# A change to a kernel

A Trainium2 kernel in Tile. Each change is traced through the code before it is run; then its result is given, and at the end why.

## The inputs

From the reference program:

~~~python
D_MODEL = 1024
BATCH = 1
SEQ = 2048
DEPTH = 1
ATTN_HEADS = 4
ATTN_HEAD_DIM = 64
ATTN_V_DIM = 2 * ATTN_HEAD_DIM
ATTN_WIDTH = ATTN_HEADS * ATTN_V_DIM
QK_COLS = ATTN_HEADS * 2 * ATTN_HEAD_DIM
Q_BLOCK = 128
CONV_CHANNELS = D_MODEL // 2
CONV_WIDTH = 31
N_BRANCHES = 2
IN_COLS = 2 * QK_COLS + ATTN_WIDTH + 2 * CONV_CHANNELS + N_BRANCHES * D_MODEL
N_GROUPS = 4
EXPERTS_PER_GROUP = 8
N_EXPERTS = N_GROUPS * EXPERTS_PER_GROUP
EXPERT_FF = D_MODEL // 2
TOP_K = 2
MOE_BLOCK = 128
PLE_DIM = 256
EPS = 1e-6
kernel_name = "hybrid_diffattn_conformer_hmoe_block"
~~~

The reference program's inputs, by name, type and shape:

~~~text
x: float32 [1, 2048, 1024]
p: float32 [1, 1, 2048, 256]
norm_mix: float32 [1, 1024]
w_in: float32 [1, 1024, 4608]
b_conv_in: float32 [1, 1024]
b_gate: float32 [1, 2048]
q_norm: float32 [1, 2, 64]
k_norm: float32 [1, 2, 64]
lambda_q1: float32 [1, 64]
lambda_k1: float32 [1, 64]
lambda_q2: float32 [1, 64]
lambda_k2: float32 [1, 64]
subln: float32 [1, 128]
w_attn_out: float32 [1, 512, 1024]
conv_w: float32 [1, 31, 512]
conv_b: float32 [1, 512]
conv_ln_g: float32 [1, 512]
conv_ln_b: float32 [1, 512]
w_conv_out: float32 [1, 512, 1024]
b_conv_out: float32 [1, 1024]
w_o: float32 [1, 1024, 1024]
norm_ffn: float32 [1, 1024]
w_router_group: float32 [1, 1024, 4]
b_router_group: float32 [1, 4]
w_router_expert: float32 [1, 1024, 32]
b_router_expert: float32 [1, 32]
w1: float32 [1, 32, 1024, 512]
w3: float32 [1, 32, 1024, 512]
w2: float32 [1, 32, 512, 1024]
norm_ple: float32 [1, 1024]
w_ple_gate: float32 [1, 1024, 1024]
b_ple_gate: float32 [1, 1024]
w_ple_proj: float32 [1, 256, 1024]
~~~

## The kernel

This version passes the check below. Parts that the changes do not touch are left out, as marked.

~~~python
import math
from contextlib import ExitStack
import numpy as np
import concourse.bass as bass
import concourse.tile as tile
from concourse import mybir
F32 = mybir.dt.float32
F32R = mybir.dt.float32r
BF16 = mybir.dt.bfloat16
I32 = mybir.dt.int32
AF = mybir.ActivationFunctionType
ALU = mybir.AluOpType
AX = mybir.AxisListType
PSUM = bass.MemoryType.PSUM
DRAM = bass.MemoryType.DRAM
P = 128
S = 2048
D = 1024
NT = S // P
NK = D // P
H = 4
HD = 64
# ... lines 23 to 26 left out
NE = 32
NG = 4
EPG = 8
FF = 512
HALF = 1024
HT = HALF // P
NBLK = S // P
GATES_LATE = 12
PR_BUFS = 11
QK_AFTER = 10
LN_AFTER = (4, 9)
LOGITS_AFTER = 2
# ... lines 39 to 58 stand in the diff
    ("g_mix", 8), ("b_ca", 4), ("b_cg", 4), ("b_gate", 16), ("qg", 1), ("kg", 1), ("subln", 1),
    ("conv_w", 4 * CW), ("conv_b", 4), ("ln_g", 4), ("ln_b", 4), ("b_co", 8), ("g_ffn", 8),
):
    PV[_n] = (_o, _o + _w)
    _o += _w
NPV = _o
def f32(ap):
# ... lines 66 to 73 stand in the diff
        self.stop = stop
    def split(self, hi, lo, x, lo_eng=None):
        nc = self.nc
        nc.scalar.activation(hi, x, AF.Copy)
        (lo_eng or nc.vector).tensor_tensor(lo, x, f32(hi), ALU.subtract)
    def mm3(self, ps, lh, ll, rh, rl, start, stop):
        nc = self.nc
        nc.tensor.matmul(ps, lh, rh, start=start, stop=False)
        nc.tensor.matmul(ps, lh, rl, start=False, stop=False)
        nc.tensor.matmul(ps, ll, rh, start=False, stop=stop)
# ... lines 84 to 86 left out
    def build(self):
        tc, nc = self.tc, self.nc
        with ExitStack() as ctx:
            cp = ctx.enter_context(tc.tile_pool(name="const", bufs=1, reuse_waits="tile"))
            self.dr = ctx.enter_context(tc.tile_pool(name="scratch", bufs=1, space=DRAM, reuse_waits="tile"))
            self.consts(cp)
            dr = self.dr
            self.QH = dr.tile([H, P, S], F32R, name="QH")
            self.QL = dr.tile([H, P, S], F32R, name="QL")
            self.KH = dr.tile([H, P, S], F32R, name="KH")
            self.KL = dr.tile([H, P, S], F32R, name="KL")
            self.V = dr.tile([H, P, NT, 2, P], F32R, name="V")
            self.G = dr.tile([16, P, S], F32, name="G")
            self.AT = dr.tile([4, P, S], F32, name="AT")
            self.HD = dr.tile([S, D], F32, name="HD")
            self.T = dr.tile([S + PADS, D], F32, name="T")
            self.PJ = dr.tile([S // 2, D], F32, name="PJ")
            self.Y = dr.tile([2 * (S + PADS), D], F32, name="Y")
            self.ctx = ctx
            self.CT = dr.tile([4, P, S], F32, name="CT")
            with ExitStack() as uctx:
                self.up = uctx.enter_context(tc.tile_pool(name="u", bufs=1, reuse_waits="tile"))
                self.mix()
                self.attn()
            for st in ("keep", "merge", "moe", "ple"):
                if self.stop == st:
                    break
                getattr(self, st)()
    def keep(self):
        cp = self.ctx.enter_context(self.tc.tile_pool(name="keep", bufs=1, reuse_waits="tile"))
        self.gl = cp.tile([P, NT, NG], F32, name="gl")
        self.nc.vector.memset(self.base, 0.0)
# ... lines 119 to 124 stand in the diff
        cst = cp.tile([P, 4, P], F32, name="cst")
        self.pvt = cp.tile([P, NPV], F32, name="pvt")
        self.bc = cp.tile([P, 36 + 4 * HD], F32, name="bc")
        self.tokm = cp.tile([P, 2 * NT + 1], F32, name="tokm")
        self.maskb = cp.tile([P, P], BF16, name="maskb")
        self.identb = cp.tile([P, P], BF16, name="identb")
        self.trib = cp.tile([P, P], BF16, name="trib")
        self.ident = cst[:, 0, :]
# ... lines 133 to 137 left out
        self.onesb = cp.tile([P, P], BF16, name="onesb")
        nc.vector.memset(self.onesb, 1.0)
        self.st = cp.tile([P, H, NT], F32, name="st")
        self.neglam = cp.tile([P, 1], F32, name="neglam")
        self.s0 = cp.tile([P, H, NT], F32, name="s0")
        self.ones1 = cp.tile([P, 1], F32, name="ones1")
        nc.vector.memset(self.ones1, 1.0)
        self.eps = cp.tile([P, 1], F32, name="eps")
        nc.vector.memset(self.eps, EPS)
        self.qg8 = cp.tile([P, 1], F32, name="qg8")
        nc.scalar.activation(self.neglam, self.ones1, AF.Sqrt)
        def late():
            nc.sync.dma_start(cst, A["cst"])
            nc.sync.dma_start(self.pvt, A["pv"])
# ... lines 152 to 155 left out
            nc.gpsimd.dma_start(self.bc, A["bc"])
            nc.gpsimd.dma_start(self.tokm, A["tokm"])
        self.late_consts = late
    def rstd(self, pool, ss, shape, n, tag, bufs=None):
# ... lines 160 to 164 left out
    def mix(self):
        tc, nc, A = self.tc, self.nc, self.A
        with ExitStack() as ctx:
            sp = ctx.enter_context(tc.tile_pool(name="sp", bufs=2, reuse_waits="tile"))
            cvp = ctx.enter_context(tc.tile_pool(name="cv", bufs=1, reuse_waits="tile"))
            wp = ctx.enter_context(tc.tile_pool(name="w", bufs=4, reuse_waits="tile"))
            px = ctx.enter_context(tc.tile_pool(name="px", bufs=4, space=PSUM, reuse_waits="tile"))
            pp = ctx.enter_context(tc.tile_pool(name="pp", bufs=4, space=PSUM, reuse_waits="tile"))
# ... lines 173 to 176 left out
            def gate_weights(j):
                tiles = [wp.tile([P, 4, 384], dt, name=n, tag=n, bufs=b) for n, dt, b in (("wraw", F32, 2), ("wh", F32R, 4), ("wl", F32R, 4))]
                return self.gate_weights(j, [t.rearrange("p a b -> p (a b)")[:, :1024] for t in tiles])
            def weights(src, cols, parts=(0, 1), lo_eng=None):
                hs, ls = [], []
                for q in parts:
                    raw = wp.tile([P, 4, 384], F32, name="wraw", tag="wraw", bufs=2)[:, :, :cols]
                    nc.sync.dma_start(raw, src[q])
                    wh = wp.tile([P, 4, 384], F32R, name="wh", tag="wh")[:, :, :cols]
                    wl = wp.tile([P, 4, 384], F32R, name="wl", tag="wl")[:, :, :cols]
                    self.split(wh, wl, raw, lo_eng)
                    hs += [wh[:, i, :] for i in range(4)]
                    ls += [wl[:, i, :] for i in range(4)]
                return hs, ls
            steps = [("u", 0, 0), ("u", 0, 1)]
            for hf in range(2):
# ... lines 193 to 195 left out
                if hf == 0:
                    last = [[("gate", hf, j, (n,)) for j in range(ng - 3, ng)] for n in range(2)]
                    gates = gates[:-3] + last[0] + [("u", 1, 0)] + last[1] + [("u", 1, 1)]
# ... lines 199 to 204 left out
            held = {}
            def fetch(st):
                kind, hf, j, _ = st
                if st[:3] not in held:
                    if kind == "head":
                        w = weights(A["wqkv"][j], 384)
                    else:
                        w = gate_weights(j) if kind == "gate" else weights(A["wc"][j], 256)
                    held[st[:3]] = w
                return held[st[:3]]
            u, nu, w, self.taps, self.todo = None, ([[] for _ in range(NK)], [[] for _ in range(NK)]), None, [], []
            for i, st in enumerate(steps):
                if st[0] == "u":
                    raw, also = None, ()
                    if i == 0:
                        co = cvp.tile([P, 4, HALF], F32, name="co", tag="co")
                        raw = [co[:, q, :].rearrange("p (k t) -> p k t", k=2) for q in range(4)]
                        first = []
                        also = [self.late_consts]
                        also += [lambda q=q: first.append(weights(A["wc"][0], 256, (q,), nc.gpsimd)) for q in range(2)]
                    got = self.mix_u(st[1] * HALF, st[2], raw, also)
# ... lines 226 to 232 left out
                t0 = hf * HALF
# ... lines 234 to 239 left out
                nxt = [x for x in steps[i + 1 : i + 3] if x[0] != "u"]
# ... lines 241 to 266 left out
    def after(self, us, f):
# ... lines 268 to 273 left out
        for _, f in due:
# ... lines 275 to 282 left out
    def mix_u(self, t0, n, raw=None, also=()):
        nc, A, sp, px = self.nc, self.A, self.sp, self.px
        uh, ul = ([self.up.tile([P, 512], F32R, name=f"{x}{k}{n}", tag=f"{x}{k}{n}") for k in range(NK)] for x in ("uh", "ul"))
        a = t0 + n * 512
        src = A["xT"].rearrange("(k p) t -> p k t", p=P)
        ss = sp.tile([P, 4], F32, name="ss", tag="ss")
        for t in range(4):
            xt = sp.tile([P, D], F32, name="xt", tag=("qk", "vt")[t % 2])
            nc.sync.dma_start(xt, A["x"][a + t * P : a + (t + 1) * P, :])
            nc.scalar.activation(xt, xt, AF.Square, accum_out=ss[:, t : t + 1])
        xs = []
# ... lines 294 to 302 left out
        R = px.tile([P, 512], F32, name="R", tag="px")
# ... lines 304 to 310 left out
        ps = self.pp.tile([P, 512], F32, name="ps", tag="ps")
# ... lines 312 to 342 left out
    def gate_weights(self, j, tiles, lo_eng=None):
        raw, wh, wl = tiles
# ... lines 345 to 347 left out
    def mix_gate(self, j, t0, w, u, ns=(0, 1)):
# ... lines 349 to 357 left out
        (wh, wl), (uh, ul) = w, u
# ... lines 359 to 363 left out
                ps = self.pp.tile([P, 512], F32, name="ps", tag="ps")[:, :384]
# ... lines 365 to 386 left out
    def mix_qk(self, h, qn, c0):
# ... lines 388 to 394 left out
        for ps, gain, DH, DL in ((tq, self.qg8, self.QH, self.QL), (tk, self.pv("kg"), self.KH, self.KL)):
            hi = sp.tile([P, 512], F32R, name="qhi", tag="qhi")
            lo = sp.tile([P, 512], F32R, name="qlo", tag="qlo")
# ... lines 398 to 401 left out
    def mix_ln(self, co, t0, n):
        nc, gp, px = self.nc, self.gp, self.px
        c = [co[:, j, n * 512 : (n + 1) * 512] for j in range(4)]
        def total(parts):
            acc = gp.tile([P, 512], F32, name="lnacc", tag="lnacc", bufs=2)
            nc.gpsimd.tensor_tensor(acc, parts(0), parts(1), ALU.add)
            for j in (2, 3):
                nc.gpsimd.tensor_tensor(acc, acc, parts(j), ALU.add)
            return acc
# ... lines 411 to 431 left out
    def attn(self):
        tc, nc = self.tc, self.nc
        with ExitStack() as ctx:
            kp = ctx.enter_context(tc.tile_pool(name="kv", bufs=2, reuse_waits="tile"))
            sp = ctx.enter_context(tc.tile_pool(name="asp", bufs=2, reuse_waits="tile"))
            self.pS = ctx.enter_context(tc.tile_pool(name="pS", bufs=ATTN_PSUM[0], space=PSUM, reuse_waits="tile"))
            self.pO = ctx.enter_context(tc.tile_pool(name="pO", bufs=ATTN_PSUM[1], space=PSUM, reuse_waits="tile"))
            self.pT = ctx.enter_context(tc.tile_pool(name="pT", bufs=ATTN_PSUM[2], space=PSUM, reuse_waits="tile"))
            self.pp = ctx.enter_context(tc.tile_pool(name="pG", bufs=ATTN_PSUM[3], space=PSUM, reuse_waits="tile"))
# ... lines 441 to 446 left out
            groups = [(h, g) for h in range(H) for g in range(NT // 2)]
            def probs(h, g):
                if g == 0:
                    self.Kt = []
                    for m in range(2):
                        ms = slice(m * HD, (m + 1) * HD)
# ... lines 453 to 467 left out
            for n, hg in enumerate(groups):
# ... lines 469 to 480 left out
                last = pr
# ... lines 482 to 486 left out
    def attn_probs(self, h, g, Qt, Kt):
# ... lines 488 to 494 left out
        for qi in range(2):
# ... lines 496 to 499 left out
            for m in range(2):
# ... lines 501 to 506 left out
                for c, w in enumerate(ws):
                    n = max(w, 256)
                    last = c == nch - 1
# ... lines 510 to 551 left out
    def attn_out(self, h, g, prs, Vt):
# ... lines 553 to 555 left out
        for b in range(g + 1):
            tp = self.pT.tile([P, 2, 256], F32, name="tp", tag="tp")
            for j in range(2):
                for qi in range(2):
                    kt = 2 * b + j
                    src = prs[qi][kt // 4][0][:, 0, kt % 4 * P : (kt % 4 + 1) * P] if kt <= 2 * g + qi else self.zero
# ... lines 562 to 576 left out
    def merge(self):
        tc, nc, A = self.tc, self.nc, self.A
        with ExitStack() as ctx:
            mp = ctx.enter_context(tc.tile_pool(name="mm", bufs=1, reuse_waits="tile"))
            self.wp = ctx.enter_context(tc.tile_pool(name="mw", bufs=MERGE_W[1], reuse_waits="tile"))
            self.raws = MERGE_W[0]
            sp = ctx.enter_context(tc.tile_pool(name="msp", bufs=2, reuse_waits="tile"))
            pp = ctx.enter_context(tc.tile_pool(name="mpp", bufs=3, space=PSUM, reuse_waits="tile"))
            px = ctx.enter_context(tc.tile_pool(name="mpx", bufs=2, space=PSUM, reuse_waits="tile"))
            pr = ctx.enter_context(tc.tile_pool(name="mpr", bufs=1, space=PSUM, reuse_waits="tile"))
# ... lines 587 to 602 left out
            def branch(src, q, tag):
                hi = mp.tile([P, 2048], F32R, name=tag + "h", tag=tag + "h").rearrange("p (j c) -> p j c", j=4)
                lo = mp.tile([P, 2048], F32R, name=tag + "l", tag=tag + "l").rearrange("p (j c) -> p j c", j=4)
                for j in range(4):
                    raw = sp.tile([P, 512], F32, name="braw", tag="braw", bufs=3)
                    nc.sync.dma_start(raw, src[j, :, q * 512 : (q + 1) * 512])
                    if tag == "ba":
                        R = px.tile([P, 512], F32, name="aR", tag="tps")
# ... lines 611 to 634 left out
            for q in range(4):
# ... lines 636 to 639 left out
                for j in range(NK):
# ... lines 641 to 651 left out
                    wh, wl = (x.rearrange("p (m k c) -> p m k c", m=2, k=4) for x in ready.pop(0))
# ... lines 653 to 666 left out
                for cc in range(4):
# ... lines 668 to 670 left out
                    for t in range(4):
                        ps = pp.tile([P, 512], F32, name="mps", tag="mps")[:, :256]
                        ts = slice(t * P, (t + 1) * P)
                        for k in range(NK):
                            wh, wl = w[k // 4]
# ... lines 676 to 691 left out
    def wait(self, x, after):
        self.tc.add_manual_dep(x.ins, after.ins.name, mybir.DependencyInfo(mybir.DependencyClass.Sync, mybir.DependencyReason.DATA))
# ... lines 694 to 700 left out
    def logits(self, cc, t, hq, lp):
        nc, sp = self.nc, self.sp
        ps = self.px.tile([P, 512], F32, name="tps", tag="tps")
# ... lines 704 to 708 left out
        def products():
            for i in range(4):
                k = cc * 2 + i % 2
                first, last = cc == 0 and t == 0 and i == 0, cc == 3 and t == 2 and i == 3
                nc.tensor.matmul(lp[:, t + i // 2, :], hT[:, i * P : (i + 1) * P], self.wr[:, k, :], start=first, stop=last)
# ... lines 714 to 730 left out
    def route(self, q, L):
        nc, sp = self.nc, self.sp
        V = nc.vector
        n = 0
        def new(*shape, dt=F32):
            nonlocal n
            n += 1
            return sp.tile([P, *shape], dt, name=f"r{n}", tag=f"r{n}", bufs=1)
        def bc(ap, shape, axis):
            return ap.unsqueeze(axis).to_broadcast([P, *shape])
        def first(vals, top, k):
# ... lines 742 to 745 left out
            V.tensor_reduce(i, c, AX.X, ALU.min)
# ... lines 747 to 750 left out
        V.tensor_reduce(gmax, gl, AX.X, ALU.max)
        og = first(gl, gmax, NG)
        V.tensor_tensor(self.gl[:, q * 4 : q * 4 + 4, :], gl, bc(gmax, (4, NG), 2), ALU.subtract)
        es, ev, ev2 = new(4, NG, EPG), new(4, EPG), new(4, EPG)
        V.tensor_tensor(es, el, bc(og, (4, NG, EPG), 3), ALU.mult)
        V.tensor_reduce(ev, es.rearrange("p t g e -> p t e g"), AX.X, ALU.add)
        V.tensor_reduce(m1, ev, AX.X, ALU.max)
        o1 = first(ev, m1, EPG)
        V.scalar_tensor_tensor(ev2, o1, -1e30, ev, ALU.mult, ALU.add)
        V.tensor_reduce(m2, ev2, AX.X, ALU.max)
        o2 = first(ev2, m2, EPG)
        E = []
        for o in (o1, o2):
            e = new(4, NG, EPG)
            V.tensor_tensor(e, bc(og, (4, NG, EPG), 3), bc(o, (4, NG, EPG), 2), ALU.mult)
            E.append(e.rearrange("p t g e -> p t (g e)"))
        Sb = new(4, NE, dt=BF16)
# ... lines 768 to 773 left out
        code = new(4, NE)
        V.tensor_tensor(code, pre[:, :4, :], bc(self.base, (4, NE), 1), ALU.add)
        V.tensor_tensor(self.base, pre[:, 4, :], self.base, ALU.add)
        V.scalar_tensor_tensor(code, code, float(NE), bc(self.iota[:, :NE], (4, NE), 1), ALU.mult, ALU.add)
        ck = new(4, 2)
        for k in range(2):
            tmp = new(4, NE)
            V.tensor_tensor(tmp, E[k], code, ALU.mult)
            V.tensor_reduce(ck[:, :, k], tmp, AX.X, ALU.add)
        ci, mi, bi, mf, bf = (new(4, 2, dt=dt) for dt in (I32, I32, I32, F32, F32))
# ... lines 784 to 790 left out
        for t in range(4):
            for k in range(2):
# ... lines 793 to 795 left out
                ob = sp.tile([P, NBLK * NE], F32R, name="ob", tag="ob")
                V.tensor_scalar(ob, self.rc[:, : NBLK * NE], bf[:, t, k : k + 1], self.tokm[:, i : i + 1], ALU.is_equal, ALU.mult)
                nc.tensor.matmul(self.tab, oh, ob, start=i == 0, stop=i == 2 * NT - 1)
    def pick(self):
        nc, sp = self.nc, self.sp
        V = nc.vector
        N = NBLK * NE
        diag, own32, me = self.rc[:, N : N + P], self.rc[:, N + P : N + P + NE], self.rc[:, N + P + NE : N + P + NE + 1]
        def new(name, *shape, dt=F32):
            return sp.tile([P, *shape], dt, name=name, tag="k" + name, bufs=1)
        tab = sp.tile([P, N], F32, name="tabs", tag="ob")
        V.tensor_copy(tab, self.tab)
        vals, tmp = new("vals", 3), new("tmp", NE)
        V.tensor_copy(vals[:, 0:1], me)
        V.tensor_tensor(tmp, self.base, own32, ALU.mult)
        V.tensor_reduce(vals[:, 1:2], tmp, AX.X, ALU.add)
        row, mine, rank, slot, half = new("row", NE), new("mine", 1), new("rank", 1), new("slot", 1), new("half", 1)
        V.scalar_tensor_tensor(row, self.base, -float(NE), self.iota[:, :NE], ALU.mult, ALU.add)
        V.memset(row[:, :1], -1e6)
        V.tensor_tensor(tmp, row, own32, ALU.mult)
        V.tensor_reduce(mine, tmp, AX.X, ALU.add)
        V.tensor_scalar(tmp, row, mine, None, ALU.is_lt)
        V.tensor_reduce(rank, tmp, AX.X, ALU.add)
        V.tensor_scalar(slot, rank, -4.0, 2.0 * NE - 1, ALU.mult, ALU.add)
        V.tensor_single_scalar(half, rank, NE / 2.0, ALU.is_ge)
        V.tensor_tensor(slot, slot, half, ALU.mult)
        V.scalar_tensor_tensor(slot, rank, 2.0, slot, ALU.mult, ALU.add)
        own, bd = new("own", NE), new("bd", 4, NE)
        V.tensor_scalar(own, self.iota[:, :NE], slot, None, ALU.is_equal)
        V.tensor_tensor(bd, own.unsqueeze(1).to_broadcast([P, 4, NE]), diag.rearrange("p (j s) -> p j s", j=4), ALU.mult)
        nb = new("nb", 1, dt=I32)
        V.tensor_scalar_add(half, vals[:, 1:2], float(P - 1))
        V.tensor_copy(nb, half)
# ... lines 829 to 831 left out
        for g in range(4):
            nc.tensor.transpose(tp[:, g * P : (g + 1) * P], tab[:, g * P : (g + 1) * P], self.ident)
        turned = sp.tile([P, N], F32, name="turned", tag="hT")
        V.tensor_copy(turned, tp)
        dp = self.px.tile([P, N], F32, name="dps", tag="tps")
        for g in range(4):
            nc.tensor.matmul(dp[:, g * P : (g + 1) * P], turned[:, g * P : (g + 1) * P], bd.rearrange("p j s -> p (j s)"), start=g == 0, stop=g == 3)
        free = sp.tile([P, N], F32, name="free", tag="hT")
        V.tensor_scalar(free, dp, 0.0, self.tokm[:, 2 * NT :], ALU.is_ge, ALU.mult)
        V.scalar_tensor_tensor(self.dst, dp, 2.0 * S, free, ALU.add, ALU.add)
        V.tensor_single_scalar(self.idx, self.dst, 1, ALU.arith_shift_right)
# ... lines 843 to 849 stand in the diff
            for k in range(2):
                a = t % 4 * 256 + k * P
                (ph, pl), (wh, wl) = pt[t % 8 // 4], w[k]
                ks, ns = slice(a, a + P), slice(n * 512, (n + 1) * 512)
                self.mm3(ps, ph[:, ks], pl[:, ks], wh[:, ns], wl[:, ns], k == 0, k == 1)
            self.nc.scalar.copy(o[:, n * 512 : (n + 1) * 512], ps)
    def project(self, parts):
        for t, tag in zip(range(0, 8, 2), ("bch", "bcl") * 2):
            o = self.mp.tile([P, 2, D], F32, name="pj", tag=tag)
            for i in range(2):
                self.projected(t + i, parts[2:], parts[:2], self.pp, "mps", o[:, i, :])
            self.nc.gpsimd.dma_start(self.PJ[t * P : (t + 2) * P, :].rearrange("(i p) d -> p i d", p=P), o)
    def moe(self):
        tc, nc, A = self.tc, self.nc, self.A
        ET = mybir.EngineType
        ctx = self.ctx
        self.wp = ctx.enter_context(tc.tile_pool(name="ew", bufs=MOE_W[1], reuse_waits="tile"))
        self.raws = MOE_W[0]
# ... lines 868 to 967 stand in the diff
        return c
    def unit(self, src, lo_eng=None, after=None):
        nc = self.nc
        raw = self.wp.tile([P, 1024], F32, name="eraw", tag="eraw", bufs=self.raws)
        load = nc.sync.dma_start(raw, src)
        if after:
            self.wait(load, after)
        wh = self.wp.tile([P, 1024], F32R, name="ewh", tag="ewh")
        wl = self.wp.tile([P, 1024], F32R, name="ewl", tag="ewl")
        self.split(wh, wl, raw, lo_eng)
        return wh, wl
    def gather(self, idx, xs=None):
        if xs is None:
            xs = self.xp.tile([P, D], F32, name="xs", tag="xs")
        self.gathered = self.nc.gpsimd.indirect_dma_start(
# ... lines 983 to 1009 stand in the diff
        self.nc.tensor.matmul(ps[:FEW], x[:, :FEW], w[1], start=False, stop=False)
        if not start:
            self.nc.tensor.matmul(ps, x, w[0], start=False, stop=stop)
    def total(self, into, ps):
# ... lines 1014 to 1057 stand in the diff
            if few:
# ... lines 1059 to 1094 stand in the diff
        e = self.ep.tile([P, NT, NG + 1], F32, name="we", tag="we", bufs=1)
        den, e2 = self.ep.tile([P, NT], F32, name="den", tag="den", bufs=1), e[:, :, NG]
        m1, m2 = (self.tops[:, i, :] for i in range(1, 3))
        V.tensor_copy(e[:, :, :NG], self.gl)
        V.tensor_tensor(e2, m2, m1, ALU.subtract)
        nc.scalar.activation(e, e, AF.Exp)
        V.tensor_reduce(den, e[:, :, :NG], AX.X, ALU.add)
        V.scalar_tensor_tensor(self.wt[:, :, 1], e2, 1.0, den, ALU.add, ALU.mult)
        V.reciprocal(self.wt[:, :, 0], self.wt[:, :, 1])
        V.tensor_tensor(self.wt[:, :, 1], e2, self.wt[:, :, 0], ALU.mult)
    def ple(self):
        nc, A, ep = self.nc, self.A, self.ep
        w = self.last[NE]
        wpp, pt, wg = w[:2], w[2:4], (w[4:8], w[8:])
        big = lambda name, tag, **k: self.wp.tile([P, D], F32, name=name, tag=tag, **k)
        gb = [big(f"gb{i}", "eraw", bufs=self.raws) for i in range(2)]
        for i in range(2):
            nc.sync.dma_start(gb[i], A["gbple"][i])
        self.weights()
        order = [*range(8, NT), *range(8)]
        pj, h2, xt = {}, {}, {}
        def projection(i):
# ... lines 1117 to 1119 left out
            pj[t] = big("pj", "eraw", bufs=self.raws)
            if t < 8:
                nc.sync.dma_start(pj[t], self.PJ[t * P : (t + 1) * P, :])
            else:
                self.projected(t, pt, wpp, self.ed, "ed", pj[t])
        def combined(i):
# ... lines 1126 to 1128 left out
            a = t * P
            h = h2[t] = big("h2", "ewh")
            nc.sync.dma_start(h, self.HD[a : a + P, :])
            for k in range(2):
                ys = big("ys", "ewl")
                nc.sync.dma_start(ys, self.Y[:, :].rearrange("(s k) d -> s k d", k=2)[a : a + P, k, :])
                nc.vector.scalar_tensor_tensor(h, ys, self.wt[:, t, k : k + 1], h, ALU.mult, ALU.add)
            hn = ep.tile([P, D], F32, name="hn", tag="y")
            ss = ep.tile([P, 1], F32, name="pss", tag="pss")
# ... lines 1138 to 1144 stand in the diff
        for i, t in enumerate(order):
            x = xt[t]
            sg = self.xp.tile([P, D], F32, name="psg", tag="xs")
            for c in range(2):
# ... lines 1149 to 1155 stand in the diff
                if c == 0:
                    combined(i + 1)
            projection(i + AHEAD)
            nc.vector.tensor_tensor(sg, sg, pj[t], ALU.mult)
            nc.gpsimd.tensor_tensor(sg, sg, h2[t], ALU.add)
            nc.scalar.dma_start(self.out[t * P : (t + 1) * P, :], sg)
def layout(inputs):
    a = {k: np.asarray(v)[0] for k, v in inputs.items()}
# ... lines 1164 to 1168 left out
    def pc(v):
        return v.reshape(-1, P).T
# ... lines 1171 to 1182 left out
    we, wc = a["w_attn_out"].reshape(4, P, NK, P), a["w_conv_out"].reshape(4, P, NK, P)
    w13 = np.stack([a["w1"], a["w3"]], 1).reshape(NE, 2, 4, 2, P, 2, 256)
    out = {
        "tokm": np.concatenate([
            (np.arange(2 * S, dtype=np.float32) - 2 * S).reshape(NT, P, 2).transpose(1, 0, 2).reshape(P, -1), i[:, None],
        ], 1),
        "wac": np.stack([we, wc]).transpose(3, 2, 0, 1, 4).reshape(NK, P, 1024),
        "wo": a["w_o"].reshape(2, 4, P, 4, 256).transpose(3, 0, 2, 1, 4).reshape(NK, P, 1024),
        "g_ffn": bcast(a["norm_ffn"]),
        "wr": np.concatenate([a["w_router_group"], a["w_router_expert"]], 1).reshape(NK, P, 36).transpose(1, 0, 2),
        "we": np.concatenate([
            w13.transpose(0, 5, 2, 4, 3, 1, 6).reshape(NE, 8, P, 1024), a["w2"].reshape(NE, 4, P, D),
        ], 1),
        "wpg": a["w_ple_gate"].reshape(4, 2, P, 2, 512).transpose(3, 0, 2, 1, 4).reshape(2, 4, P, 1024),
        "wpp": a["w_ple_proj"].reshape(2, P, D).transpose(1, 0, 2).reshape(P, 2 * D),
        "gbple": np.stack([bcast(a["norm_ple"]), bcast(a["b_ple_gate"])]),
        "pT": a["p"][0].reshape(2, 8, P, 2, P).transpose(0, 4, 1, 3, 2).reshape(2, P, 2048),
        "rc": np.concatenate([
            np.broadcast_to(np.arange(NBLK * NE), (P, NBLK * NE)), np.kron(np.eye(4), np.ones((NE, NE))),
# ... lines 1202 to 1204 left out
        "x": x, "xT": f(x.T), "pv": f(pv), "cst": f(cst),
        "wqkv": np.stack([cols((h * P, P), (512 + h * P, P), (1024 + h * P, P)) for h in range(H)]),
        "wc": np.stack([cols((1536 + j * P, P), (2048 + j * P, P)) for j in range(4)]),
        "wg": a["w_in"][:, 2560:].reshape(NK, P, 16, P).transpose(2, 1, 0, 3).reshape(16, P, D),
    }
    return {k: f(v) for k, v in out.items()}
def body(tc, A, out, stop=None):
    k = K(tc, A, out, stop)
    k.build()
    return k
def kernel(**inputs):
# ... lines 1216 to 1219 left out
    A = {k[3:]: nc.dram_tensor(k, v.shape, mybir.dt.from_np(v.dtype), kind="ExternalInput").ap() for k, v in arrays.items()}
    out = nc.dram_tensor("out", (S, D), F32, kind="ExternalOutput").ap()
    with tile.TileContext(nc) as tc:
        body(tc, A, out)
    r = run_bass_kernel_spmd(nc, [arrays], core_ids=[0])
    return r.results[0]["out"].reshape(1, S, D)
~~~

## The check

Each version is built for the chip and then run in the instruction-level simulator with its race detector on. The run must end, and the outputs must be finite and agree with the reference within bounds. A version can fail by a data race, a semaphore race, a deadlock, NaN or inf, wrong values, a read of memory that it has not written, or a refusal by the build. The simulator fills memory that was never written with NaN and refuses most reads of bytes that still belong to an earlier tile. Tile gives a tile its slot at its first write; tiles of one tag take their slots in the order in which the code first writes them, while other ready work may be reordered; a deadlock over slots is found when the kernel is built. The race detector takes semaphore waits and drains, with what follows from them, as order. Queue order serves between TensorE's matmuls and transposes, except in the row-tile case below; on another engine it does not order a compute instruction's write after an earlier compute instruction's read, whatever the distance. It also counts as data races, when nothing orders them, two engines on one PSUM bank and 32-partition quadrant, reads included; two matmuls from different row tiles of one tiling mode into one bank and quadrant; and two Pool instructions in which different Q7 cores both read or both write the same 16 partitions, the cores being counted from each operand's start partition. A wait on an engine's compute instruction covers its earlier compute instructions. Most reads of SBUF or PSUM bytes last written under another tensor's name are refused, padding included.

## Change 1, to the kernel above

~~~diff
--- before.py
+++ after.py
@@ -39,20 +39,20 @@
 MERGE_W = (2, 5)
 AHEAD = 6
 EARLY = 4
-MOE_W = (9, 15)
-POOL_UNITS = (2, 6, 10)
-PULLS = (1, 1, 1, 2, 3, 2, 2)
+MOE_W = (9, 14)
 PADS = 64
 U_POOL = (2, 1)
 FEW = 64
-HALF_FEW = 5
-XT1_AT = 0
+FULL, PART = P, FEW
+PLAN = [[FULL, FULL], [FULL, FULL, PART]] + [[FULL, FULL]] * 3 + [[FULL, PART]] * 11 + [[FULL]] * 9 + [[PART]] * 7
+SLOTS = [PLAN[s // 2 if s % 2 == 0 else NE - 1 - s // 2] for s in range(NE)]
 ATTN_PSUM = (4, 1, 2, 1)
 COMMON = 2
 GATE_LO = "gpsimd"
 AT_ENG = "scalar"
 LATE_FIRST = 0
 LEAD = (2, 200)
+UNIT_US = 1.25
 PV = {}
 _o = 0
 for _n, _w in (
@@ -66,8 +66,6 @@
     return ap.bitcast(F32)
 def halves(x):
     return [x[:, :1024], x[:, 1024:]]
-def AGAIN(nc, out, ps, sb):
-    nc.gpsimd.tensor_copy(out, sb)
 class K:
     def __init__(self, tc, A, out, stop=None):
         self.tc, self.nc, self.A, self.out = tc, tc.nc, A, out
@@ -119,6 +117,7 @@
         self.dst = cp.tile([P, NBLK * NE], I32, name="dst")
         self.idx = cp.tile([P, NBLK * NE], I32, name="idx")
         self.slots = cp.tile([1, 3, NE], I32, name="slots")
+        self.over = cp.tile([1, 1], I32, name="over")
         self.xp = self.ctx.enter_context(self.tc.tile_pool(name="xp", bufs=2, reuse_waits="tile"))
     def consts(self, cp):
         nc, A = self.nc, self.A
@@ -843,7 +842,15 @@
         vp = self.pr.tile([P, 5, NE], F32, name="vp", tag="pre")
         for c in range(3):
             nc.tensor.matmul(vp[:1, c, :], vals[:NE, c : c + 1], own[:NE, :], start=c == 0, stop=c == 2)
-        V.tensor_copy(self.slots, vp[:1, :3, :])
+        V.tensor_copy(self.slots[:, :2, :], vp[:1, :2, :])
+        caps, again, over = new("caps", NE), new("again", NE), new("over", 1)
+        for e in range(NE):
+            V.memset(caps[:1, e : e + 1], float(sum(SLOTS[e])))
+        V.tensor_tensor(again[:1], vp[:1, 1, :], caps[:1], ALU.is_gt)
+        V.tensor_tensor(again[:1], again[:1], vp[:1, 2, :], ALU.mult)
+        V.tensor_copy(self.slots[:, 2, :], again[:1])
+        V.tensor_reduce(over[:1], again[:1], AX.X, ALU.max)
+        V.tensor_copy(self.over, over[:1])
     def projected(self, t, pt, w, pool, tag, o):
         for n in range(2):
             ps = pool.tile([P, 512], F32, name="pps", tag=tag)
@@ -868,100 +875,201 @@
         self.ep = ctx.enter_context(tc.tile_pool(name="ep", bufs=2, reuse_waits="tile"))
         self.eu = ctx.enter_context(tc.tile_pool(name="eu", bufs=2, space=PSUM, reuse_waits="tile"))
         self.et = ctx.enter_context(tc.tile_pool(name="et", bufs=2, space=PSUM, reuse_waits="tile"))
-        self.ed = ctx.enter_context(tc.tile_pool(name="ed", bufs=2, space=PSUM, reuse_waits="tile"))
-        engines = [ET.PE, ET.Activation, ET.DVE, ET.Pool, ET.SP]
+        self.ed = ctx.enter_context(tc.tile_pool(name="ed", bufs=4, space=PSUM, reuse_waits="tile"))
+        self.engines = [ET.PE, ET.Activation, ET.DVE, ET.Pool, ET.SP]
         col = lambda t, e, b: t[:, b * NE + e : b * NE + e + 1]
-        val = lambda i, e, lo, hi, eng=engines: nc.values_load(self.slots[0:1, i, e : e + 1], engines=eng, min_val=lo, max_val=hi)
-        def rows(e, b):
-            return self.gather(col(self.idx, e, b)) if e < NE else None
-        W, src = {}, []
+        W, src, last = {}, [], {}
         self.last = W
-        def pull(n, after=None):
-            for _ in range(n):
-                i = sum(len(w) for w in W.values())
-                e, c = i // 12, i % 12
-                if e > NE:
-                    return
-                if c == 0:
-                    W[e] = []
-                    if e == NE:
-                        src[:] = halves(A["wpp"]) + halves(A["pT"][1]) + [A["wpg"][c, i] for c in range(2) for i in range(4)]
-                    elif e:
-                        i = val(0, e, 0, NE - 1, [ET.SP])
-                        src[:] = [A["we"][bass.ds(i, 1), c] for c in range(12)]
+        pe, dve, pulled = 0.0, 0.0, 0
+        def pull(after=None):
+            nonlocal pulled, dve
+            e, c = pulled // 12, pulled % 12
+            if c == 0:
+                W[e] = []
+                if e == NE:
+                    src[:] = halves(A["wpp"]) + halves(A["pT"][1]) + [A["wpg"][c, i] for c in range(2) for i in range(4)]
+                elif e:
+                    i = nc.values_load(self.slots[0:1, 0, e : e + 1], engines=[ET.SP], min_val=0, max_val=NE - 1)
+                    src[:] = [A["we"][bass.ds(i, 1), c] for c in range(12)]
+                else:
+                    src[:] = [A["we"][0, c] for c in range(12)]
+            W[e].append(self.unit(src[c], None, after))
+            pulled += 1
+            dve = max(dve, pe) + UNIT_US
+        def did(us):
+            nonlocal pe
+            pe += us
+            while dve <= pe and pulled < 12 * NE + 12 and (pulled < MOE_W[1] or pulled - MOE_W[1] in last):
+                pull()
+        def small(us):
+            nonlocal dve
+            dve = max(dve, pe) + us
+        class Job:
+            def __init__(j, k, e, b, few, ends):
+                j.k, j.e, j.b, j.few, j.ends = k, e, b, few, ends
+                j.R = slice(0, FEW if few else P)
+                j.done = False
+        def rows(k):
+            if k < len(jobs) and jobs[k].x is None:
+                j = jobs[k]
+                j.x = self.xp.tile([P, D], F32, name="xs", tag="xs")[j.R]
+                self.gather(col(self.idx, j.e, j.b)[j.R], j.x)
+        def X(j):
+            if j is None or j.done:
+                return
+            j.done = True
+            j.xt = self.turned(j.x, j.few)
+            rows(j.k + 2)
+            small(0.64 if j.few else 1.28)
+            did(0.5 if j.few else 0.87)
+        def U(j, f, g):
+            while pulled <= 12 * j.e + 4 * f + 2 * g + 1:
+                pull()
+            w = W[j.e]
+            if g == 0:
+                j.u = self.eu.tile([P, 512], F32, name="ups", tag="eu")
+            if j.few:
+                self.products_few(w, j.xt, f, j.u, g)
+            else:
+                for i in range(2):
+                    self.products(w, j.xt, f, j.u, g, i)
+            if j.ends:
+                for c in range(2):
+                    last[12 * j.e + 4 * f + 2 * g + c] = True
+            if g == 1:
+                j.h = self.gated(j.u, j.few)
+                small(1.1 if j.few else 0.4)
+            did(1.82 if j.few else 2.72)
+        def T(j):
+            j.ht = self.turn(j.h, j.few)
+            small(0.4)
+            did(0.2)
+        def DN(j, f):
+            while pulled <= 12 * j.e + 8 + 2 * f + 1:
+                pull()
+            if f == 0:
+                j.yd = [self.ed.tile([P, 512], F32, name="yd", tag="ed") for _ in range(2)]
+            y = self.ep.tile([P, D], F32, name="y", tag="y") if f else None
+            for n in range(2):
+                self.down(W[j.e], j.yd, f, n, j.ht, j.few)
+                if f:
+                    yn = y[j.R, n * 512 : (n + 1) * 512]
+                    if j.few:
+                        self.total(yn, j.yd[n])
+                        small(0.68)
                     else:
-                        src[:] = [A["we"][0, c] for c in range(12)]
-                W[e].append(self.unit(src[c], nc.gpsimd if c in POOL_UNITS else nc.vector, after))
-        def many(e, w, n, xt, fill):
-            g = self.ep.tile([P, D], F32, name="g", tag="y")
-            self.gather(col(self.idx, e, 2), g)
-            self.block(w, xt, col(self.dst, e, 1), fill)
-            with tc.If(n > 2 * P):
-                self.turned(g, True, xt[3])
-                with tc.If(n > 2 * P + FEW) as full:
-                    self.block(w, xt, col(self.dst, e, 2), y=g)
-                    with tc.If(n > 3 * P):
-                        with tc.For_i(3, val(2, e, 0, NBLK), 1) as i:
-                            b = i * NE + e
-                            self.gather(self.column(self.idx, b, "ix"), g)
-                            self.block(w, self.turned(g, True, xt[3]), self.column(self.dst, b, "dx"), y=g)
-                with full.Else():
-                    self.block(w, xt, col(self.dst, e, 2), y=g, few=True)
+                        nc.scalar.copy(yn, j.yd[n])
+                if n and j.ends:
+                    for c in range(2):
+                        last[12 * j.e + 8 + 2 * f + c] = True
+                did(0.91 if j.few else 1.36)
+            if f:
+                self.scatter(y, col(self.dst, j.e, j.b), j.R)
+        jobs, groups = [], []
+        for e, plan in enumerate(SLOTS):
+            new = []
+            for b, n in enumerate(plan):
+                new.append(Job(len(jobs), e, b, n == PART, False))
+                new[-1].x = None
+                jobs.append(new[-1])
+            new = [new[:2], new[2:]] if len(new) > 2 else [new]
+            new[-1][-1].ends = True
+            groups += new
+        for j, x in zip(jobs, self.first):
+            j.x = x
         self.ctx.enter_context(tc.manual_schedule(engines={ET.SP}))
-        xt, xt1 = (self.turned(x, more=i == 1) for i, x in enumerate(self.first))
-        pull(EARLY)
-        pull(12 - EARLY, self.gathered)
-        xs0 = rows(1, 0)
-        with tc.manual_schedule(engines=set(engines)):
-            for e in range(NE):
-                w = W[e]
-                h0 = self.gated(self.raised(w, xt, 0, self.ups("eu")), "hd")
-                u1 = self.ups("eu")
-                fill = lambda i: self.products(w, xt, 1, u1, 0, i)
-                pull(PULLS[0])
-                n = val(1, e, 0, S)
-                with tc.If(n > P) as more:
-                    if e % 2:
+        with tc.manual_schedule(engines=set(self.engines)):
+            X(jobs[0])
+            X(jobs[1])
+            for _ in range(EARLY):
+                pull()
+            for _ in range(EARLY, 12):
+                pull(self.gathered)
+            held = lambda: None
+            for i, g in enumerate(groups):
+                nxt = groups[i + 1][0] if i + 1 < len(groups) else None
+                a = g[0]
+                X(a)
+                U(a, 0, 0)
+                held()
+                held = lambda: None
+                if len(g) == 2:
+                    b = g[1]
+                    X(b)
+                    U(a, 0, 1)
+                    U(b, 0, 0)
+                    T(a)
+                    a0 = a.ht
+                    U(b, 0, 1)
+                    U(a, 1, 0)
+                    T(b)
+                    b0 = b.ht
+                    U(a, 1, 1)
+                    a.ht = a0
+                    DN(a, 0)
+                    U(b, 1, 0)
+                    T(a)
+                    U(b, 1, 1)
+                    b.ht = b0
+                    DN(b, 0)
+                    X(nxt)
+                    T(b)
+                    DN(a, 1)
+                    DN(b, 1)
+                else:
+                    U(a, 0, 1)
+                    if nxt and not (a.few and nxt.few):
+                        X(nxt)
+                    U(a, 1, 0)
+                    T(a)
+                    U(a, 1, 1)
+                    DN(a, 0)
+                    X(nxt)
+                    T(a)
+                    held = lambda a=a: DN(a, 1)
+            held()
+            while pulled < 12 * NE + 12:
+                pull()
+            self.rest()
+    def rest(self):
+        tc, nc, A, engines = self.tc, self.nc, self.A, self.engines
+        ET = mybir.EngineType
+        some = nc.values_load(self.over[0:1, 0:1], engines=engines, min_val=0, max_val=NBLK)
+        with tc.If(some > 0):
+            raw = self.wp.tile([P, 1024], F32, name="eraw", tag="eraw", bufs=self.raws)
+            both = self.ep.tile([P, NK, 2 * P], F32R, name="rw", tag="xt").rearrange("p a b -> p (a b)")
+            hi, lo = halves(both)
+            def unit(src):
+                nc.sync.dma_start(raw, src)
+                self.split(hi, lo, raw)
+                return hi, lo
+            with tc.For_i(0, NE, 1) as e:
+                n = nc.values_load(self.slots[0:1, 2, bass.ds(e, 1)], engines=engines, min_val=0, max_val=NBLK)
+                with tc.If(n > 0):
+                    i = nc.values_load(self.slots[0:1, 0, bass.ds(e, 1)], engines=[ET.SP], min_val=0, max_val=NE - 1)
+                    with tc.For_i(0, n, 1) as b:
                         x = self.ep.tile([P, D], F32, name="g", tag="y")
-                        xt1 = self.turned(self.gather(col(self.idx, e, 1), x), more=True)
-                    with tc.If(n > P + FEW) as full:
-                        many(e, w, n, xt1, fill)
-                    with full.Else():
-                        self.block(w, xt1, col(self.dst, e, 1), fill, few=True)
-                with more.Else():
-                    for i in range(2):
-                        fill(i)
-                def also(at):
-                    nonlocal xt1
-                    if e % 2 and e + 1 < NE and at == XT1_AT:
-                        xt1 = self.turned(xs1, more=True)
-                def between(n):
-                    pull(PULLS[5 + n])
-                    if n == 0:
-                        also(3)
-                t0 = self.turn(h0, self.halves())
-                pull(PULLS[1])
-                self.products(w, xt, 1, u1, 1, 0)
-                also(0)
-                self.products(w, xt, 1, u1, 1, 1)
-                h1 = self.gated(u1, "hd")
-                pull(PULLS[2])
-                yd = self.yds()
-                self.down(w, yd, 0, 0, t0)
-                also(1)
-                t1 = self.turn(h1, self.halves())
-                pull(PULLS[3])
-                self.down(w, yd, 0, 1, t0)
-                if e + 1 < NE:
-                    xt = self.turned(xs0)
-                also(2)
-                xs0 = rows(e + 2, 0)
-                if e % 2 == 0:
-                    xs1 = rows(e + 2, 1)
-                pull(PULLS[4])
-                self.lowered(w, yd, t1, col(self.dst, e, 0), pull=between)
-                if e == 0:
-                    pull(MOE_W[1] - 12 - PULLS[0])
+                        self.gather(self.column(self.idx, b * NE + e, "ix"), x)
+                        xt = self.turned(x, False)
+                        yd = [self.ed.tile([P, 512], F32, name="yd", tag="ed") for _ in range(2)]
+                        for f in range(2):
+                            u = self.eu.tile([P, 512], F32, name="ups", tag="eu")
+                            for c in range(4):
+                                self.products({4 * f + c: unit(A["we"][bass.ds(i, 1), 4 * f + c])}, xt, f, u, c, None)
+                            ht = self.turn(self.gated(u, False), False)
+                            for k in range(2):
+                                wk = unit(A["we"][bass.ds(i, 1), 8 + 2 * f + k])
+                                for m in range(2):
+                                    ms = slice(m * 512, (m + 1) * 512)
+                                    self.mm3(yd[m], ht[:, k, :], ht[:, 2 + k, :], wk[0][:, ms], wk[1][:, ms], f + k == 0, f + k == 2)
+                        y = self.ep.tile([P, D], F32, name="y", tag="y")
+                        for m in range(2):
+                            nc.scalar.copy(y[:, m * 512 : (m + 1) * 512], yd[m])
+                        self.scatter(y, self.column(self.dst, b * NE + e, "dx"), slice(0, P))
+    def scatter(self, y, dst, R):
+        self.nc.gpsimd.indirect_dma_start(
+            out=self.Y[:, :], out_offset=bass.IndirectOffsetOnAxis(ap=dst[R], axis=0), in_=y[R], in_offset=None
+        )
     def column(self, t, b, tag):
         c = self.ep.tile([P, 1], I32, name=tag, tag=tag)
         self.nc.gpsimd.tensor_copy(c, t[:, bass.ds(b, 1)])
@@ -983,27 +1091,19 @@
             out=xs, out_offset=None, in_=self.T[:, :], in_offset=bass.IndirectOffsetOnAxis(ap=idx, axis=0)
         )
         return xs
-    def turned(self, x, more=False, into=None):
+    def turned(self, x, few):
         nc = self.nc
-        if into is None:
-            into = self.ep.tile([P, NK, 2 * P + FEW * more], F32R, name="xt", tag="xt" + "m" * more, bufs=1)
-        lo = into[:, :, P + FEW * more :]
-        for g in range(2):
+        n, groups = (FEW, 1) if few else (P, 2)
+        into = self.ep.tile([P, NK, 2 * n], F32R, name="xt", tag="fx" if few else "xt", bufs=1 if few else 2)
+        each = NK // groups
+        for g in range(groups):
             ps = self.et.tile([P, 512], F32, name="tps", tag="et")
-            for k in range(4):
-                c = g * 4 + k
-                nc.tensor.transpose(ps[:, k * P : (k + 1) * P], x[:, c * P : (c + 1) * P], self.ident)
-            s = slice(g * 4, g * 4 + 4)
-            self.split(into[:, s, :P], lo[:, s, :], ps.rearrange("p (k c) -> p k c", k=4))
-            if more:
-                AGAIN(nc, into[:, s, P : P + FEW], ps.rearrange("p (k c) -> p k c", k=4)[:, :, :FEW], into[:, s, :FEW])
-        return into[:, :, :P], lo, into[:, :, P : 2 * P], into
-    def ups(self, tag):
-        return self.eu.tile([P, 512], F32, name="ups", tag=tag)
-    def yds(self):
-        return [self.ed.tile([P, 512], F32, name="yd", tag="ed") for _ in range(2)]
-    def halves(self):
-        return self.ep.tile([P, 4, P], F32R, name="hh", tag="hh")
+            for k in range(each):
+                c = g * each + k
+                nc.tensor.transpose(ps[:, k * n : (k + 1) * n], x[:, c * P : (c + 1) * P], self.ident[:n, :n])
+            s = slice(g * each, (g + 1) * each)
+            self.split(into[:, s, :n], into[:, s, n:], ps.rearrange("p (k c) -> p k c", k=each))
+        return into
     def both(self, ps, x, w, start, stop):
         if start:
             self.nc.tensor.matmul(ps, x, w[0], start=True, stop=False)
@@ -1014,44 +1114,36 @@
         self.nc.scalar.copy(into, ps[FEW:])
         self.nc.vector.tensor_tensor(into, into, ps[:FEW], ALU.add)
     def products(self, w, xt, f, ps, g, i):
+        for k in range(4 * g, 4 * g + 4) if i is not None else (2 * g, 2 * g + 1):
+            wk = [x[:, k % 2 * 512 : (k % 2 + 1) * 512] for x in w[4 * f + k // 2]]
+            if i != 1:
+                self.nc.tensor.matmul(ps, xt[:, k, :P], wk[0], start=k == 0, stop=False)
+                self.nc.tensor.matmul(ps, xt[:, k, :P], wk[1], start=False, stop=False)
+            if i != 0:
+                self.nc.tensor.matmul(ps, xt[:, k, P:], wk[0], start=False, stop=k == NK - 1)
+    def products_few(self, w, xt, f, ps, g):
         for k in range(4 * g, 4 * g + 4):
             wk = [x[:, k % 2 * 512 : (k % 2 + 1) * 512] for x in w[4 * f + k // 2]]
-            if i:
-                self.nc.tensor.matmul(ps, xt[1][:, k, :], wk[0], start=False, stop=k == NK - 1)
-            else:
-                self.nc.tensor.matmul(ps, xt[0][:, k, :], wk[0], start=k == 0, stop=False)
-                self.nc.tensor.matmul(ps, xt[0][:, k, :], wk[1], start=False, stop=False)
-    def raised(self, w, xt, f, ps, half=lambda: None, few=False):
+            self.both(ps, xt[:, k, :], wk, k == 0, k == NK - 1)
+    def gated(self, ps, few):
+        nc, hd, R = self.nc, self.ep.tile([P, 256], F32, name="hd", tag="hd"), slice(0, FEW if few else P)
         if few:
-            for k in range(NK):
-                wk = [x[:, k % 2 * 512 : (k % 2 + 1) * 512] for x in w[4 * f + k // 2]]
-                self.both(ps, xt[2][:, k, :], wk, k == 0, k == NK - 1)
-                if k == HALF_FEW:
-                    half()
-            return ps
-        for g in range(2):
-            for i in range(2):
-                self.products(w, xt, f, ps, g, i)
-            if g == 0:
-                half()
-        return ps
-    def gated(self, ps, tag, t=None):
-        nc, hd, R = self.nc, self.ep.tile([P, 256], F32, name="hd", tag=tag, bufs=1), slice(0, P)
-        if t is not None:
+            t = self.ep.tile([P, 512], F32, name="ft", tag="ft", bufs=1)[R]
             self.total(t, ps)
-            ps, R = t, slice(0, FEW)
+            ps = t
         nc.scalar.activation(hd[R], ps[:, :256], AF.Silu)
         nc.vector.tensor_tensor(hd[R], hd[R], ps[:, 256:], ALU.mult)
         return hd
-    def turn(self, hd, ht, few=False):
+    def turn(self, hd, few):
         n = FEW if few else P
+        ht = self.ep.tile([P, 4, P], F32R, name="hh", tag="hh", bufs=3)
         ps = self.et.tile([P, 512], F32, name="hps", tag="et")[:, : 2 * n]
         for k in range(2):
             self.nc.tensor.transpose(ps[:, k * n : (k + 1) * n], hd[:n, k * P : (k + 1) * P], self.ident[:n, :n])
         hi, lo = (ht[:, :2, :FEW], ht[:, :2, FEW:]) if few else (ht[:, :2], ht[:, 2:])
         self.split(hi, lo, ps.rearrange("p (k c) -> p k c", k=2))
         return ht
-    def down(self, w, yd, f, n, ht, few=False):
+    def down(self, w, yd, f, n, ht, few):
         for k in range(2):
             wk = [x[:, n * 512 : (n + 1) * 512] for x in w[8 + 2 * f + k]]
             start, stop = f == 0 and k == 0, f == 1 and k == 1
@@ -1059,36 +1151,6 @@
                 self.both(yd[n], ht[:, k, :], wk, start, stop)
             else:
                 self.mm3(yd[n], ht[:, k, :], ht[:, 2 + k, :], *wk, start, stop)
-    def lowered(self, w, yd, ht, dst, y=None, pull=lambda n: None, few=False):
-        nc = self.nc
-        if y is None:
-            y = self.ep.tile([P, D], F32, name="y", tag="y")
-        R = slice(0, FEW if few else P)
-        for n in range(2):
-            self.down(w, yd, 1, n, ht, few)
-            yn = y[R, n * 512 : (n + 1) * 512]
-            if few:
-                self.total(yn, yd[n])
-            else:
-                nc.scalar.copy(yn, yd[n])
-            pull(n)
-        nc.gpsimd.indirect_dma_start(
-            out=self.Y[:, :], out_offset=bass.IndirectOffsetOnAxis(ap=dst[R], axis=0), in_=y[R], in_offset=None
-        )
-    def block(self, w, xt, dst, fill=lambda i: None, y=None, few=False):
-        if y is None:
-            y = self.ep.tile([P, D], F32, name="y", tag="y")
-        part = lambda f: y[:FEW, f * 512 : (f + 1) * 512] if few else None
-        t0 = self.halves()
-        h0 = self.gated(self.raised(w, xt, 0, self.ups("ev"), few=few), "he", part(0))
-        h1 = self.gated(self.raised(w, xt, 1, self.ups("ev"), lambda: self.turn(h0, t0, few), few), "he", part(1))
-        yd = self.yds()
-        self.down(w, yd, 0, 0, t0, few)
-        self.down(w, yd, 0, 1, t0, few)
-        fill(0)
-        t1 = self.turn(h1, self.halves(), few)
-        fill(1)
-        self.lowered(w, yd, t1, dst, y, few=few)
     def weights(self):
         nc = self.nc
         V = nc.vector
@@ -1138,7 +1200,7 @@
             nc.scalar.activation(hn, h, AF.Square, accum_out=ss)
             r = self.rstd(ep, ss, [P, 1], D, "p")
             nc.vector.scalar_tensor_tensor(hn, h, r, gb[0], ALU.mult, ALU.mult)
-            xt[t] = self.turned(hn, more=i % 2 == 1)
+            xt[t] = self.turned(hn, False)
         for i in range(AHEAD):
             projection(i)
         combined(0)
@@ -1149,7 +1211,7 @@
                 ps = self.eu.tile([P, 512], F32, name="gps", tag="eu")
                 for k in range(NK):
                     wh, wl = (x[:, k % 2 * 512 : (k % 2 + 1) * 512] for x in wg[c][k // 2])
-                    self.mm3(ps, x[0][:, k, :], x[1][:, k, :], wh, wl, k == 0, k == NK - 1)
+                    self.mm3(ps, x[:, k, :P], x[:, k, P:], wh, wl, k == 0, k == NK - 1)
                 cs = slice(c * 512, (c + 1) * 512)
                 nc.vector.tensor_tensor(sg[:, cs], ps, gb[1][:, cs], ALU.add)
                 nc.scalar.activation(sg[:, cs], sg[:, cs], AF.Sigmoid)
~~~

### Trace

1. The diff, hunk by hunk.
- Constants: `MOE_W` becomes (9, 14). `PLAN` and `SLOTS` give each slot 1 to 3 blocks of 128 or 64 rows. `UNIT_US` is new.
- `AGAIN` is removed.
- `keep`: new tile `over`, [1,1] I32.
- `pick`: tiles `caps`, `again`, `over`; `slots[:, 2]` becomes the block count of slots that overflow.
- `moe`: pool `ed` goes to 4 bufs and tag "ev" is gone. A static job list replaces the `If` tree, and `pull` is paced by `did`. `rest()` and `scatter` are new.
- `turned`: tags "xt" (bufs 2) and "fx" (bufs 1). The `few` form reads 64 rows.
- `products`, `products_few`, `gated` (tag "ft" bufs 1, "hd" bufs 2) and `turn` ("hh" bufs 3) are rewritten.
- `lowered` and `block` are removed.
- `ple`: uses the new `turned` layout.

2. PSUM banks. Before: "eu" 2, "ev" 2, "et" 2, "ed" 2, total 8. After: 2 + 2 + 4 = 8. The Trainium skill, "PSUM — Partial Sum Buffer", gives 8 banks per partition, so the pools fit. `vp[:1, 1, :]` and `vp[:1, 2, :]` are each the single PSUM input of their `tensor_tensor`.

3. SBUF per partition. Removed: one ewh/ewl pair 8192 B, and xt 8192 + xtm 10240. Added: xt 16384, fx 4096, ft 2048, one more hh 2048; "he" 1024 is traded for a second "hd". Net for the pools `ew` and `ep`: 24576 − 26624 = −2048 B, so their use shrinks.

4. Coverage. `PLAN` has 1+1+3+11+9+7 = 32 entries. `SLOTS[0]` = [128,128], `SLOTS[1]` = `PLAN[31]` = [64], `SLOTS[2]` = [128,128,64], `SLOTS[31]` = `PLAN[16]` = [128]. Even slots hold ranks 0 to 15, which matches `slot = 2·rank` and, for rank ≥ 16, `2·rank + (63 − 4·rank)` = 63 − 2·rank. A slot whose count exceeds `caps` is redone from block 0 in `rest`, with the same `dst` rows.

5. Does the first job read the right rows? Jobs 0 and 1 are (slot 0, block 0) and (slot 0, block 1), both full, and take `self.first`, which the old code used for the same two blocks. `X(0)` issues `rows(2)` and `X(1)` issues `rows(3)`; with "xs" bufs 2 each gather follows the transposes that free its slot. For a `few` job, `j.x` is [64, D], the index is `col(...)[j.R]` [64,1], and each transpose writes [128, 64], eight of them filling 512 columns. No unwritten row is read. `X` runs in job order, so `j.x` exists each time.

6. Activation slots in a pair group.
- "eu": a.u0 and b.u0 take both slots. a.u1 waits for `gated(a)` of f=0, issued at `U(a, 0, 1)`, earlier.
- `j.h`: `T(a)` after `U(b, 0, 0)` reads h0; the second `T(a)` follows `U(a, 1, 1)` and reads h1.
- "hd" (2): a.h1 follows `T(a)`, b.h1 follows `T(b)`.
- "hh" (3): a0, b0, a1, then b1 reuses a0's slot after `DN(a, 0)`.
- "ed" (4): a pair takes four; a held single job's two are released by `held()` just after `U(a, 0, 0)`, before the next `DN(·, 0)`.
- "xt" (2): `X(b)` needs the slot of the previous single job, whose `U` calls are all issued. `X(nxt)` in a pair follows `U(b, 1, 1)`.
- "fx" (1): for pair [128,64] followed by slot [64], `X(nxt)` also follows `U(b, 1, 1)`. For single jobs, `not (a.few and nxt.few)` delays it; slot 2's third job (few) is followed by slot 3 (few), and the guard holds it to after `DN(a, 0)`.
None of these waits on a later instruction.

7. Weight slots: can a split be written before the unit 14 back is released? The paced pull requires `pulled - MOE_W[1] in last`, and `last` is set after the final readers are issued: units 4f+2g, +1 in `U`, and 8+2f, +1 after `down` with n=1 in `DN`. `ends` marks the last job of the last group; in a pair, a's use of each unit precedes b's, except units 10, 11 where `DN(a, 1)` precedes `DN(b, 1)`.
The forced pulls have no such test. `U(a, 0, 0)` of slot e pulls to 12e+1, needing units up to 12e−13 free, that is unit 11 of slot e−2, whose last `DN` ran in slot e−2's own group or, if held, in slot e−1's group. `U(·, f, g)` pulls to at most 12e+7, needing unit 5 of slot e−1, done. `DN(·, 1)` pulls to 12e+11, needing unit 9 of slot e−1, done. A held `DN(a, 1)` could pull units 10, 11 late, but pulls are sequential and `U` of slot e+1 has already passed them; after the last slot they need only units 8 and 9 of slot e−1, done. The final loop pulls to 395, after `held()`.

8. Slots inside `rest`. Before it, `W[NE]` holds 12 of the 14 ewh/ewl slots until `ple`; `rest` takes none of them. `raw` takes one of 9 "eraw" slots, each freed by its split. `both` ("rw") takes one "xt" slot and the loop's `turned` the other; all job tiles are released by then. On tag "y", `x` is released after its transposes and `y` takes the second slot. `halves(both)` gives two [128,1024] F32R views, written by `split` before each use.

9. Accumulation in `rest`. With `i` None, `products` runs k in (2c, 2c+1) and indexes `w[4f + k // 2]` = `w[4f + c]`, the key supplied. Both branches run; start is at k=0, stop at k=7. For the down product, `f + k == 0` holds only at (0,0) and `f + k == 2` only at (1,1). `yd[0]` and `yd[1]` are separate tiles, hence separate banks. The unit 8+2f+k matches `down`.

10. Row groups on PE. A `few` transpose reads partitions 0 to 63, always from partition 0, so there is one row tile. `both` on `xt[:, k, :]` [128, 128] holds hi in columns 0 to 63 and lo in 64 to 127; `total` adds `ps[FEW:]` and `ps[:FEW]`, an Activation read then a DVE read ordered through `into`. `ft` is written whole on rows 0 to 63 before Silu.

11. Scatter. Static jobs now run blocks that may be empty. The Trainium skill, "DMA: Bandwidth & Descriptors", wants unique destination indices. `dst = dp + 2S + free`, where `free` adds the partition number for empty entries, so they land in rows 4096 to 4223 of the 4224-row `Y`, unique within one DMA, and gather rows 2048 to 2111 of `T`. The lines that write those pad rows are left out; the old block 0 gathers also met empty entries. Successive scatters write the same pad rows, all through tile `Y`, whose write-after-write order Tile tracks.

12. `ple`. `turned(hn, False)` alternates two "xt" slots. `combined(i + 1)` is issued at c=0 of tile i and needs the slot of tile i−1, already consumed. `x[:, k, :P]` and `x[:, k, P:]` match the `split` in `turned`. `projected` keeps tag "ed" with more slots.

13. Weighing. No slot cycle, unwritten read or wrong index follows from the printed lines. The least certain part is whether the builder accepts `rest`: `values_load` at `bass.ds(e, 1)`, nested `For_i`, and `raw` and `both` allocated in the `If` but first written inside the loops; the Trainium skill does not say. The riskiest new access is the weight split reusing a slot with only 14 bufs, closed by `pulled - MOE_W[1] in last` and the counts of step 7. The forecast is a pass, with a build refusal or slot deadlock around `rest` as the main risk.

Verdict before the run: it passes the check (chance of passing: 57 in 100).

### Result

The version passed the check. It also gave the right result on a Trainium2 chip.

## Why change 1 passed

A near version deadlocked:

~~~text
DeadlockException: Deadlock detected!
Tile ewh_24505 (needed by I-24429, BassTileConditionalBlock from kernel.py::1038) is waiting for a slot of tag 'ewh' (without tag= or offset=, a tile's tag is its name) of pool 'ew' (bufs=14); only 12 of that tag's slots are held (by ewh_24344, ewh_24350, ewh_24356, ewh_24362, ewh_24368, ewh_24374, ewh_24380, ewh_24386, ewh_24392, ewh_24398, ewh_24404, ewh_24410), but this control-flow block can't start until as many are free as its body uses.
If the tiles on a line above must be live at the same time, raise bufs= for their tag or give some of them another tag.
  line 1277, in kernel: with tile.TileContext(nc) as tc:
~~~

From that version to this one:

~~~diff
--- before.py
+++ after.py
@@ -1031,5 +1031,5 @@
             while pulled < 12 * NE + 12:
                 pull()
-        self.rest()
+            self.rest()
     def rest(self):
         tc, nc, A, engines = self.tc, self.nc, self.A, self.engines
@@ -1037,4 +1037,11 @@
         some = nc.values_load(self.over[0:1, 0:1], engines=engines, min_val=0, max_val=NBLK)
         with tc.If(some > 0):
+            raw = self.wp.tile([P, 1024], F32, name="eraw", tag="eraw", bufs=self.raws)
+            both = self.ep.tile([P, NK, 2 * P], F32R, name="rw", tag="xt").rearrange("p a b -> p (a b)")
+            hi, lo = halves(both)
+            def unit(src):
+                nc.sync.dma_start(raw, src)
+                self.split(hi, lo, raw)
+                return hi, lo
             with tc.For_i(0, NE, 1) as e:
                 n = nc.values_load(self.slots[0:1, 2, bass.ds(e, 1)], engines=engines, min_val=0, max_val=NBLK)
@@ -1049,8 +1056,8 @@
                             u = self.eu.tile([P, 512], F32, name="ups", tag="eu")
                             for c in range(4):
-                                self.products({4 * f + c: self.unit(A["we"][bass.ds(i, 1), 4 * f + c])}, xt, f, u, c, None)
+                                self.products({4 * f + c: unit(A["we"][bass.ds(i, 1), 4 * f + c])}, xt, f, u, c, None)
                             ht = self.turn(self.gated(u, False), False)
                             for k in range(2):
-                                wk = self.unit(A["we"][bass.ds(i, 1), 8 + 2 * f + k])
+                                wk = unit(A["we"][bass.ds(i, 1), 8 + 2 * f + k])
                                 for m in range(2):
                                     ms = slice(m * 512, (m + 1) * 512)
~~~

The tight place is tag "ewh" of pool "ew" (`MOE_W = (9, 14)`) when `rest` starts. `while pulled < 12 * NE + 12` has finished pulling the 12 units of `W[NE]`, which `ple` reads after `rest`, so only 2 slots are free.

The near version called `self.unit(...)` inside the loops: 2 × (4 + 2) = 12 "ewh" tiles in the body. The deciding rule comes from the message: the block "can't start until as many are free as its body uses". It lists 12 holders, likely the `W[NE]` tiles, and ewh_24505, which the block I-24429 needs, waiting for a slot. Those holders are released only in `ple`, behind the block, so the build found a deadlock.

The passing version keeps the same 12 holders, but `rest` asks for no "ewh" or "ewl" slot. Its local `unit` loads into one `raw` tile (tag "eraw") and runs `self.split(hi, lo, raw)` into `halves(both)`, where `both` has `tag="xt"`. `both` and the loop's `self.turned(x, False)` take the 2 "xt" slots, whose job tiles have no reader after the last `U`.

No message shows whether `some > 0` held, so the arithmetic inside `rest` counts as not run.

The trace in hindsight. The forecast was right. Step 8 decided it: 12 of 14 slots held, "`rest` takes none of them". Step 13 rightly kept a slot deadlock around `rest` as the main risk, though it called the paced weight split the riskiest new access.

False steps:
- Step 6, "`X(b)` needs the slot of the previous single job": a full b occurs in slots 0, 2, 4, 6, 8. The singles between them are 64-row jobs on "fx", so b reuses the previous pair's b slot.
- Step 7, "except units 10, 11": no exception, a precedes b there too.

Step 5 (`self.first`) and step 11 (pad rows) rested on left-out lines. The result settles that the build accepts `rest`, with `bass.ds(e, 1)` and nested `For_i`. It does not show that the body ran.

To carry over. When a change adds a `tc.If` or `For_i` block that allocates tiles, count for each tag the slots held by tiles that the body does not use and that are still read after the block, and where there are any, check that the free remainder covers what the body uses.
